# Two-layer model with spatial gating, latent attention, memory and feed-forward

A Trainium2 kernel in Tile, and a series of changes to it. Each change is traced through the code, then its result is given.

The kernel runs 256 tokens through two layers, splitting fp32 operands into high and low parts so that most products are three matmuls into PSUM. `gemm_fm` and `gemm_tm` stream weight chunks and run caller-supplied hooks between chunks; ScalarE and VectorE make the parts and drain the banks. `gemm_seven` forms a product by column halves in steps of two 128-row blocks: marked steps use seven block products, whose four side banks `combined` turns into results, while `collected` drains the four output banks. Inside it a manual schedule keeps PE, ScalarE, VectorE and SP in written order; elsewhere tracked tile dependencies order most of the work. In the first layer `total` gathers the feed-forward sum, is transposed by `turn` and by the DMAs queued in `pending`, and is added to the residual.

## The inputs

The reference program's inputs, by name, type and shape:

~~~text
x: float32 [1, 256, 2048]
mem: float32 [1, 256, 2048]
positions: int32 [1, 256]
g_mix: float32 [2, 2048]
g_ffn: float32 [2, 2048]
g_final: float32 [2048]
w_in_a: float32 [1, 2048, 3584]
g_v: float32 [1, 1536]
w_sp: float32 [1, 12, 128, 128]
b_sp: float32 [1, 12, 128]
g_kv: float32 [2048]
w_kv_a: float32 [2048, 576]
g_kv_lat: float32 [512]
w_in_b: float32 [1, 2048, 1024]
g_q_lat: float32 [1, 512]
w_uq: float32 [1, 512, 2304]
w_uk: float32 [1, 512, 12, 128]
w_uv: float32 [1, 512, 12, 128]
g_mem: float32 [2, 2048]
w_mem_kv: float32 [2, 2048, 1024]
w_out: float32 [2, 2048, 2048]
w_ffn_up: float32 [2, 2048, 11264]
conv_w: float32 [2, 3, 11264]
conv_b: float32 [2, 11264]
w_ffn_down: float32 [2, 5632, 2048]
~~~

## The kernel

This version passes the check below. Parts that the changes do not touch are left out, as marked.

~~~python
import math
from contextlib import ExitStack, nullcontext
import concourse.bass as bass
import concourse.tile as tile
from concourse import mybir
from concourse.masks import make_identity
F32 = mybir.dt.float32
F32R = mybir.dt.float32r
I32 = mybir.dt.int32
BF16 = mybir.dt.bfloat16
AF = mybir.ActivationFunctionType
ALU = mybir.AluOpType
AX = mybir.AxisListType
P = 128
D = 2048
S = 256
NB = D // P
GH = 12
GW = GH * 128
MH = 4
MW = 512
FF = 5632
FB = FF // P
QR = 512
KR = 512
ROPE = 64
HALF = ROPE // 2
THETA = 10000.0
EPS = 1e-6
FF_GROUPS = (4, 4, 3)
PLACE = 19
WARM = 7
SEVEN = (3, 5, 1)
BOTH = ((0, 1, 2, 3, 4, 6, 5, 7), (3, 5)), ((0, 1, 2, 4, 3, 6, 7, 5), (1, 3, 5))
FIRST = (((0, 1, 2, 3, 4, 5), (3,)),)
def exact_pieces(value, bits, count):
    pieces, rest = [], value
    for _ in range(count):
        e = math.floor(math.log2(rest)) if rest > 0 else 0
        q = 2.0 ** (e - bits + 1)
        p = math.floor(rest / q) * q
        pieces.append(p)
        rest -= p
        if rest <= 0:
            break
    return pieces
def two_pi_pieces(scale, bits, count):
    from fractions import Fraction
    digits = Fraction(
# ... lines 50 to 64 left out
class Pending(list):
    def some(self):
        for f in self.pop(0) if self else ():
            f()
    def ask(self, steps, counts):
        for n in counts:
            self.append(steps[:n])
            steps = steps[n:]
        assert not steps
class Turn:
    def __init__(self, nc, p, small, n):
        self.nc, self.p, self.n = nc, p, n
        self.small = small.rearrange("p (b n c) -> p b n c", b=4, c=32)
    def squares(self, first, count):
        src = self.p[:, first * P : (first + count) * P].rearrange("p (n b c) -> p n b c", n=count, b=4)
        self.nc.vector.transpose(self.small[:, :, first : first + count, :].rearrange("p b n c -> p n b c"), src)
    def place(self, q, b):
        lanes = lambda i: slice(32 * i, 32 * i + 32)
        out = self.p[lanes(b)].rearrange("p (n q c) -> p n q c", n=self.n, q=4)[:, :, q, :]
        self.nc.sync.dma_start(out=out, in_=self.small[lanes(q), b])
    def places(self):
        return [lambda q=q, b=b: self.place(q, b) for q in range(4) for b in range(4)]
class Kernel:
    def __init__(self, ctx, tc, t, out):
        self.tc, self.nc, self.t, self.out = tc, tc.nc, t, out
        self.ctx = ctx
        self.n = 0
        self.pending = Pending()
        pool = lambda name, bufs=1, **k: ctx.enter_context(tc.tile_pool(name=name, bufs=bufs, **k))
        self.cp = pool("cp")
        self.wp = pool("wp")
        self.ap = pool("ap")
        self.ps = pool("ps", 8, space=bass.MemoryType.PSUM)
    def uid(self, s):
        self.n += 1
        return f"{s}_{self.n}"
    def psum(self, dt=F32):
        return self.ps.tile([P, 512], dt, tag="ps", name=self.uid("ps"))
    def tmp(self, pool, shape, tag, bufs=2, dt=F32):
        return pool.tile(shape, dt, tag=tag, name=self.uid(tag), bufs=bufs)
    def chunk(self, src, nk, ncol, gains=None, twice=False, place=PLACE):
        nc, n = self.nc, nk * ncol
        raw = self.wp.tile([P, 1024], F32, tag="raw", name=self.uid("raw"), bufs=4)
        hi = self.wp.tile([P, 1088], F32R, tag="whi", name=self.uid("whi"), bufs=4)
        lo = self.wp.tile([P, 1088], F32R, tag="wlo", name=self.uid("wlo"), bufs=4)
# ... lines 110 to 129 left out
    def both_halves(self, src, gain):
        nc = self.nc
        raw = self.wp.tile([P, 1024], F32, tag="raw", name=self.uid("raw"), bufs=4)
        hi = self.wp.tile([P, 1088], F32R, tag="whi", name=self.uid("whi"), bufs=4)
        lo = self.wp.tile([P, 1088], F32R, tag="wlo", name=self.uid("wlo"), bufs=4)
# ... lines 135 to 137 left out
        def load(o, engine=nc.sync, c=slice(0, 512)):
            engine.dma_start(out=raw[:, o, c], in_=src[:, o, c])
        def parts(o, c=slice(0, 512)):
            nc.scalar.activation(hi[:, o, c], raw[:, o, c], AF.Copy, scale=gain)
            nc.vector.scalar_tensor_tensor(lo[:, o, c], raw[:, o, c], gain, hi[:, o, c].bitcast(F32), ALU.mult, ALU.subtract)
        return load, parts, hi, lo
    def rows(self, w, c0, ncol):
        v = w.rearrange("(k p) c -> p k c", p=P)
        return lambda k, nk: v[:, k : k + nk, c0 : c0 + ncol]
    def mm_fm(self, jobs):
# ... lines 148 to 151 left out
        for acc, wh, wl, x, first, last in jobs:
            mm(acc, wl, x[:, :S], start=False, stop=last)
    def gemm_fm(self, src, kbs, nblk, rhs, evict, nk=2, gain=None, hooks={}):
        banks = [self.psum() for _ in range(nblk // 2)]
        accs = [bank[:, i * S : (i + 1) * S] for bank in banks for i in range(2)]
        chunks = list(range(0, len(kbs), nk))
        for c0 in range(0, len(chunks), 2):
            jobs = []
            for c in chunks[c0 : c0 + 2]:
                g = None if gain is None else [gain(kbs[c + i]) for i in range(nk)]
                hi, lo = self.chunk(src(kbs[c], nk), nk, nblk * P, g)
                for b in range(nblk):
                    cols = slice(b * P, (b + 1) * P)
                    for i in range(nk):
                        kk = c + i
                        first = kk == 0 and b % 2 == 0
                        jobs.append((accs[b], hi[:, i, cols], lo[:, i, cols], rhs(kbs[kk]), first, kk == len(kbs) - 1 and b % 2 == 1))
            self.mm_fm(jobs)
            for c in range(c0, min(c0 + 2, len(chunks))):
                for f in hooks.get(c, ()):
                    f()
        for b, bank in enumerate(banks):
            evict(2 * b, bank.rearrange("p (b s) -> p b s", b=2))
    def mm_tm(self, acc, x, tb, wh, wl, first, last):
        mm = self.nc.tensor.matmul
        xh, xl = x[:, tb * P : (tb + 1) * P], x[:, S + tb * P : S + (tb + 1) * P]
# ... lines 178 to 180 left out
    def gemm_tm(self, src, nkb, ncol, lhs, evict, nk=2, gain=None, hooks={}, late=0):
        accs = [self.psum() for _ in range(3 if late else 2)]
        nch = nkb // nk
        order = lambda *engines: self.tc.manual_schedule(engines=set(engines)) if late else nullcontext()
        ET = mybir.EngineType
        def half(c, tb, hi, lo):
            for i in range(nk):
                k = c * nk + i
                self.mm_tm(accs[tb][:, :ncol], lhs(k), tb, hi[:, i, :], lo[:, i, :], k == 0, k == nkb - 1)
        def columns(c, hi, lo, h):
            s = slice(h * S, (h + 1) * S)
            for i in range(nk):
                k = c * nk + i
                self.mm_tm(accs[1 + h][:, :S], lhs(k), 1, hi[:, i, s], lo[:, i, s], k == 0, k == nkb - 1)
        kept = []
        with order(ET.PE):
            for c in range(nch):
                g = None if gain is None else [gain(c * nk + i) for i in range(nk)]
                hi, lo = self.chunk(src(c * nk, nk), nk, ncol, g, place=0)
                half(c, 0, hi, lo)
                if late and c < nch - late:
                    for h in range(2):
                        columns(c, hi, lo, h)
                elif not late:
                    half(c, 1, hi, lo)
                else:
                    kept.append((c, hi, lo))
                for f in hooks.get(c, ()):
                    f()
            with order(ET.DVE, ET.Activation):
                if late:
                    evict(0, accs[0])
                    for h in range(2):
                        for c, hi, lo in kept:
                            columns(c, hi, lo, h)
                        evict(1 + h, accs[1 + h])
                else:
                    for tb in range(2):
                        evict(tb, accs[tb])
    def raw_load(self, src):
        raw = self.wp.tile([P, 1024], F32, tag="raw", name=self.uid("raw"), bufs=4)
# ... lines 222 to 224 left out
    def weight_parts(self, raw):
        nc, n = self.nc, raw.shape[-1]
        hi, lo = (self.wp.tile([P, 1088], F32R, tag=tag, name=self.uid(tag), bufs=4)[:, :n] for tag in ("whi", "wlo"))
        nc.scalar.activation(hi, raw, AF.Copy)
        nc.vector.tensor_tensor(lo, raw, hi.bitcast(F32), ALU.subtract)
        view = lambda x: x.rearrange("p (k c) -> p k c", c=512)
        return view(hi), view(lo)
    def block_sums(self, pool, fp, hv):
        nc = self.nc
        sums = self.tmp(fp, [P, 2, S], "c", 3).rearrange("p a (b s) -> p (a b) s", b=2)
        a11, a21, a12, a22 = hv[:, 0, :P], hv[:, 0, P:], hv[:, 1, :P], hv[:, 1, P:]
        for i, (x, y, op) in enumerate(
            ((a21, a22, ALU.add), (sums[:, 0, :], a11, ALU.subtract), (a11, a21, ALU.subtract), (a12, sums[:, 1, :], ALU.subtract))
        ):
            nc.vector.tensor_tensor(sums[:, i, :], x, y, op)
        s7 = self.tmp(pool, [P, 2, 4, P], "s7", len(SEVEN), F32R)
        nc.scalar.activation(s7[:, 0], sums, AF.Copy)
        nc.vector.tensor_tensor(s7[:, 1], sums, s7[:, 0].bitcast(F32), ALU.subtract)
        return s7
    def three(self, acc, x, w, start=False, stop=False):
        mm = self.nc.tensor.matmul
        (xh, xl), (wh, wl) = x, w
        mm(acc, xh, wh, start=start, stop=False)
        mm(acc, xh, wl, start=False, stop=False)
        mm(acc, xl, wh, start=False, stop=stop)
    def gemm_seven(self, dn, passes, h, s7, total, fresh, pool, raw7):
        nc = self.nc
        sub = lambda o, a, b: nc.vector.tensor_tensor(o, a, b, ALU.subtract)
        add = lambda o, a, b: nc.vector.tensor_tensor(o, a, b, ALU.add)
        ET = mybir.EngineType
        steps = [(half, m) for half, (order, _) in enumerate(passes) for m in order]
        src = lambda i, c: self.rows(dn, (2 * steps[i][0] + c) * 512, 512)(2 * steps[i][1], 2)
        seven = lambda i: i < len(steps) and steps[i][1] in passes[steps[i][0]][1]
        begins, ends = ([passes[half][0][at] == m for half, m in steps] for at in (0, -1))
        heavy = [[i for i in range(len(steps)) if steps[i][0] == half and seven(i)] for half in range(len(passes))]
        blocks, early, ready = {}, {}, {}
        out, side = {}, {}
        def load(i):
            half, m = steps[i]
            if not seven(i):
                blocks[i] = [self.raw_load(src(i, c)) for c in range(2)]
                return
            raw = blocks[i] = raw7()
            row = lambda j: self.rows(dn, half * 1024, 1024)(2 * m + j, 1).rearrange("p k (c n) -> p (k c) n", c=2)
            nc.sync.dma_start(out=raw[:, 0:2, :], in_=row(0))
            for c in range(2):
                nc.sync.dma_start(out=raw[:, 3 - c, :], in_=row(1)[:, c, :])
        def differences(i):
            raw = blocks[i]
            early[i] = t13, t24 = [self.tmp(pool, [P, 4, S], "gate", 2).rearrange("p (a b) s -> p a (b s)", a=2) for _ in range(2)]
            def second():
                sub(t24[:, 0, :], raw[:, 2, :], t13[:, 0, :])
                sub(t24[:, 1, :], raw[:, 3, :], t24[:, 0, :])
            return [lambda: sub(t13, raw[:, 1:3, :], raw[:, 0:2, :]), second]
        def prepare(i, beside):
            raws = blocks.pop(i)
            if seven(i):
                flat = lambda x: x.rearrange("p a s -> p (a s)")
                raws = [raws[:, 0, :], flat(raws[:, 2:4, :])] + [flat(t) for t in early.pop(i)]
            ready[i] = []
            for w in raws:
                ready[i].append(self.weight_parts(w))
                if beside:
                    beside.pop(0)()
        def block(k, tb):
            return tuple(h[:, k, o + tb * P : o + tb * P + P] for o in (0, S))
        def products(i):
            half, m = steps[i]
            parts = ready.pop(i)
            pick = lambda w, j: (w[0][:, j, :], w[1][:, j, :])
            if begins[i]:
                for key in ((0, 0), (0, 1), (1, 0), (1, 1)):
                    out[key] = self.psum()
            if not seven(i):
                for c in range(2):
                    for tb in range(2):
                        corner = tb == c == 1 and seven(i + 1) and ends[i + 1]
                        for j in range(2):
                            first, last = begins[i] and j == 0, (ends[i] or corner) and j == 1
                            self.three(out[tb, c], block(2 * m + j, tb), pick(parts[c], j), first, last)
                return
            first, last = i == heavy[half][0], i == heavy[half][-1]
            if first:
                for key in (1, 5, 6, 7):
                    side[key] = self.psum()
            s = [(s7[m][:, 0, j, :], s7[m][:, 1, j, :]) for j in range(4)]
            b11, b2, t13, t24 = parts
            self.three(side[1], block(2 * m, 0), pick(b11, 0), first, last)
            self.three(out[0, 0], block(2 * m + 1, 0), pick(b2, 1), False, ends[i])
            self.three(out[0, 1], s[3], pick(b2, 0), False, ends[i])
            self.three(side[5], s[0], pick(t13, 0), first, last)
            self.three(side[7], s[2], pick(t13, 1), first, last)
            self.three(out[1, 0], block(2 * m + 1, 1), pick(t24, 1), False, ends[i])
            self.three(side[6], s[1], pick(t24, 0), first, last)
        def place(half, tb, c):
            c0 = (2 * half + c) * 512
            return total[:, tb, c0 : c0 + 512]
        def combined(half, p):
            to = {(tb, c): place(half, tb, c) for tb in range(2) for c in range(2)}
            direct = fresh and not ends[heavy[half][-1]]
            small = lambda tag: self.tmp(pool, [P, 2, S], tag, 2).rearrange("p a s -> p (a s)")
            t = {}
            def first():
                t[1] = to[0, 0] if direct else small("a")
                nc.scalar.activation(t[1], p[1], AF.Copy)
                t[6] = small("a")
                add(t[6], t[1], p[6])
            def row():
                t[5] = to[0, 1] if direct else small("hv")
                add(t[5], t[6], p[5])
            def column():
                t[7] = to[1, 0] if direct else small("hv")
                add(t[7], t[6], p[7])
            def corner():
                t[0] = to[1, 1] if direct else t[6]
                add(t[0], t[5], p[7])
            adds = [lambda k=k, at=at: add(to[at], to[at], t[k]) for k, at in ((1, (0, 0)), (5, (0, 1)), (7, (1, 0)), (0, (1, 1)))]
            return [first, row, column, corner], [] if direct else adds
        def collected(half, accs):
            order = ((0, 0), (0, 1), (1, 0), (1, 1))
            def one(at):
                o = place(half, *at)
                if fresh and ends[heavy[half][-1]]:
                    nc.scalar.activation(o, accs[at], AF.Copy)
                else:
                    add(o, o, accs[at])
            return [lambda at=at: one(at) for at in order]
        run = lambda fs: [f() for f in fs]
        now, outs, sums, rest = [], [], [], []
        with self.tc.manual_schedule(engines={ET.PE, ET.Activation, ET.DVE, ET.SP}):
            load(0)
            load(1)
            prepare(0, [])
            for i in range(len(steps)):
                half = steps[i][0]
                if i + 2 < len(steps):
                    load(i + 2)
                if i + 1 < len(steps):
                    beside = differences(i + 2) if seven(i + 2) else []
                    if outs:
                        beside, outs = outs, []
                    elif now:
                        beside, now = [lambda fs=now: run(fs)] + beside, []
                    prepare(i + 1, beside)
                    run(beside)
                    if half and i >= heavy[half][1]:
                        run(sums[:2])
                        sums = sums[2:]
                products(i)
                if i == heavy[half][-1]:
                    now, adds = combined(half, dict(side))
                    run(sums)
                    sums = adds
                if ends[i]:
                    outs = collected(half, dict(out))
            if seven(i):
# ... lines 381 to 383 left out
    def scaled(self, out, acc, r):
        self.nc.vector.tensor_tensor(out, acc, r.rearrange("p (o s) -> p o s", o=1).to_broadcast([P, 2, S]), ALU.mult)
# ... lines 386 to 393 left out
    def split_gain(self, hl, x, g):
        nc = self.nc
        nc.scalar.activation(hl[:, :S], x, AF.Copy, scale=g)
        nc.vector.scalar_tensor_tensor(hl[:, S:], x, g, hl[:, :S].bitcast(F32), ALU.mult, ALU.subtract)
    def rstd(self, out, sums, n, pool, tag):
        nc = self.nc
        shape = list(out.shape)
# ... lines 401 to 414 left out
    def constant_product(self, left, hl):
# ... lines 416 to 418 left out
        return acc
    def square_add(self, ssum, x, first, pool):
        nc = self.nc
        q = self.tmp(pool, [P, 2, S], "sq", 2)
# ... lines 423 to 428 left out
    def constants(self):
        nc, cp = self.nc, self.cp
        self.ones = cp.tile([P, P], F32, name="ones")
        nc.vector.memset(self.ones, 1.0)
        self.ones_r = cp.tile([P, P], F32R, name="ones_r")
        nc.vector.tensor_copy(self.ones_r, self.ones)
        self.kept_gains = cp.tile([P, NG], F32, name="gains")
# ... lines 436 to 439 left out
        self.cT = cp.tile([P, 2, 4, FB * 2], F32, name="cT")
# ... lines 441 to 443 left out
    def masks(self):
        nc, cp = self.nc, self.mb
        self.ident = cp.tile([P, P], F32, name="ident")
        make_identity(nc, self.ident)
        self.keep = cp.tile([P, P], F32, name="keep")
# ... lines 449 to 453 left out
        self.fold = cp.tile([P, P], F32R, name="fold")
        for h in range(2):
            nc.vector.tensor_tensor(self.fold[:, h * ROPE : (h + 1) * ROPE], i2[:, 0, :], i2[:, 1, :], ALU.add)
        self.mask = cp.tile([P, 3 * P], F32, name="mask")
# ... lines 458 to 463 left out
    def keep_gains(self):
        self.nc.vector.tensor_copy(self.kept_gains, self.gT)
        self.gT = self.kept_gains
    def gain(self, name, k):
        c = self.g[name] + k
        return self.gT[:, c : c + 1]
    def rope_tables(self, la):
        nc, t, cp = self.nc, self.t, self.cp
        pi = la.tile([P, S], I32, name="pos_i")
        nc.sync.dma_start(out=pi, in_=t["positions"].rearrange("(o s) -> o s", o=1).to_broadcast([P, S]))
        rows = la.tile([P, 96], F32, name="rope_rows")
        for i, v in enumerate(INV_FREQ):
            q, e = divmod(i, 16)
            nc.gpsimd.memset(rows[:, 32 * q : 32 * q + 32].rearrange("p (a e) -> p a e", a=2)[:, :, e], v)
        for a in range(2):
            nc.gpsimd.memset(rows[:, 64 + 16 * a : 80 + 16 * a], 1.0 if a else -1.0)
        turned = la.tile([P, 96], F32, name="rope_turned")
        nc.vector.transpose(turned, rows)
        inv = la.tile([P, 1], F32, name="inv")
        for b in range(4):
            lanes = slice(32 * b, 32 * b + 32)
            nc.gpsimd.tensor_copy(inv[lanes], turned[lanes, 32 * (b % 2) : 32 * (b % 2) + 1])
        sign = turned[:, 64:65]
        pos, k = (self.tmp(la, [P, 2, S], "u", 2) for _ in range(2))
        ang, sn = pos[:, 1, :], k[:, 1, :]
        pos, k = pos[:, 0, :], k[:, 0, :]
        nc.vector.tensor_copy(pos, pi)
        nc.vector.tensor_scalar(ang, pos, inv, None, ALU.mult)
        magic = 12582912.0
        for scale, pieces in ((4096.0, two_pi_pieces(4096, 7, 9)), (1.0, two_pi_pieces(1, 10, 5))):
            nc.vector.tensor_scalar(k, ang, 1.0 / (2 * math.pi * scale), magic, ALU.mult, ALU.add)
            nc.vector.tensor_scalar(k, k, magic, None, ALU.subtract)
            for p in pieces:
                nc.vector.scalar_tensor_tensor(ang, k, -p, ang, ALU.mult, ALU.add)
        nc.vector.tensor_scalar(ang, ang, 3.1415925, -3.1415925, ALU.min, ALU.max)
        nc.scalar.activation(sn, ang, AF.Sin)
        nc.scalar.activation(k, ang, AF.Sin, scale=0.5)
        nc.vector.tensor_tensor(k, k, k, ALU.mult)
        self.cosT = self.mb.tile([P, S], F32, name="cosT")
        self.sinT = self.mb.tile([P, S], F32, name="sinT")
        nc.vector.tensor_scalar(self.cosT, k, -2.0, 1.0, ALU.mult, ALU.add)
        nc.vector.tensor_scalar(self.sinT, sn, sign, None, ALU.mult)
    def squares(self, total, x, h, pool):
        nc = self.nc
        x = x[:, 4 * h : 4 * h + 4, :]
        if h == 0:
            nc.scalar.activation(total, x, AF.Square)
            return
        sq = self.tmp(pool, [P, 4, S], "sq4", 2)
        nc.scalar.activation(sq, x, AF.Square)
        nc.vector.tensor_tensor(total, total, sq, ALU.add)
    def both_sums(self, total, pool):
        nc = self.nc
        ssum = self.tmp(pool, [P, S], "ssum0", 2)
# ... lines 518 to 522 left out
        return acc
    def column_rstd(self, acc, rt, pool, one_pass):
        self.rstd(rt, acc[:, S : S + 2], D, self.cp, "rt")
        if not one_pass:
# ... lines 527 to 545 left out
    def start(self):
        nc, t, tc = self.nc, self.t, self.tc
        self.x = self.ap.tile([P, NB, S], F32, name="xT")
        self.xhl = self.operand_blocks()
        mhl = self.ap.tile([P, NB, 512], F32R, tag="big", name=self.uid("memhl"))
        self.kT = [self.mk.tile([P, MH, 2 * S], F32R, name="kT0"), self.mb.tile([P, MH, S], F32, name="kT1")]
        self.mv = [pool.tile([P, 2, MW], F32, name=self.uid("mv")) for pool in (self.mk, self.mb)]
        self.rt = self.cp.tile([P, 2], F32, name="rt0")
        self.rb = self.tmp(self.cp, [P, S], "rbc", 2)
        with tc.tile_pool(name="st", bufs=1) as st:
            self.gp = st
            first = st.tile([P, NG + NB * S], F32, name="memT")
            self.gT = first[:, :NG]
            mT = first[:, NG:].rearrange("p (k s) -> p k s", k=NB)
            mrt = st.tile([P, 2], F32, name="mrt")
            mrb = st.tile([P, S], F32, name="mrb")
            mparts = st.tile([P, 4, S], F32, name="mparts")
            xparts = st.tile([P, 4, S], F32, name="xparts")
            def mem(k, n, engine=nc.sync):
                cols = slice(NG + k * S if k else 0, NG + (k + n) * S)
                engine.dma_start(out=first[:, cols], in_=t["mem"][:, cols])
            def load(h):
                k = slice(4 * h, 4 * h + 4)
                nc.sync.dma_start(out=self.x[:, k, :], in_=t["x"][:, k, :])
            def operand(h):
                for k in range(2 * h, 2 * h + 2):
                    self.split_gain(self.xhl(k, 1)[:, 0, :], self.x[:, k, :], self.gain("g_mix", k))
            call = lambda f, *a: lambda: f(*a)
            sums = lambda x, parts, *hs: [call(self.squares, parts, x, h, st) for h in hs]
            kept = {}
            def ask(name, parts):
                kept[name] = self.both_sums(parts, st)
            def columns(name, rt):
                kept[name + "d"] = self.column_rstd(kept[name], rt, st, name == "m")
            def rows(name, rb):
                self.row_rstd(rb, kept[name + "d"], name == "m")
            k0 = {}
# ... lines 583 to 588 left out
            def key_parts(b):
                self.split_pair(self.kT[0][:, b : b + 2, :], k0[b])
            def ev(l, tb, acc):
                nc.scalar.activation(self.mv[l][:, tb, :], acc, AF.Copy, scale=mrt[:, tb : tb + 1])
# ... lines 593 to 664 left out
            self.gemm_tm(self.rows(w[1], 0, MW), NB, MW, m, lambda tb, acc: ev(1, tb, acc), gain=g, hooks=hooks[1])
    def memory_scores(self, l, h, q, pool, p):
        nc = self.nc
        acc = self.psum()
# ... lines 669 to 689 left out
    def memory_out(self, l, h, pT, hl):
        nc, v = self.nc, self.mv[l]
        o = self.psum()
        for mb in range(2):
            nc.tensor.matmul(o[:, :S], v[:, mb, h * P : (h + 1) * P], pT[:, mb * S : (mb + 1) * S], start=mb == 0, stop=mb == 1)
        self.split(hl[:, GH + h, :], o[:, :S])
    def add_residual(self, j, acc):
        x = self.x[:, j : j + 2, :]
        self.nc.vector.tensor_tensor(x, acc, x, ALU.add)
    def operand_blocks(self):
        parts = [self.ap.tile([P, NB // 2, 512], F32R, tag=f"xhl{i}", name=self.uid("xhl")) for i in range(2)]
        return lambda k, n: parts[k // 8][:, k % 8 : k % 8 + n, :]
    def new_hl(self):
        self.xhl = self.operand_blocks()
        self.ssum = self.tmp(self.cp, [P, S], "ssum", 2)
    def next_operand(self, j, gain):
        x = self.x[:, j : j + 2, :]
        if gain is None:
            self.split_pair(self.xhl(j, 2), x)
        else:
            for i in range(2):
                self.split_gain(self.xhl(j + i, 1)[:, 0, :], x[:, i, :], gain(j + i))
        self.square_add(self.ssum, x, j == 0, self.mb)
    def w_out(self, l, hl, order, hooks={}):
        self.new_hl()
        def group(g):
            def evict(b, acc):
                self.add_residual(4 * g + b, acc)
                self.next_operand(4 * g + b, lambda j: self.gain("g_ffn", l * NB + j))
# ... lines 719 to 721 left out
    def ffn(self, l, sums, total, fresh, raw7, after=None, hooks={}, tokens=None):
# ... lines 723 to 727 left out
        with self.tc.tile_pool(name=self.uid("ff"), bufs=1) as fp:
            g0, rest = 0, []
            for part, ng in enumerate(FF_GROUPS):
                last = part == len(FF_GROUPS) - 1
                s7 = {}
                h = self.ap.tile([P, NB, 512], F32R, tag="big", name=self.uid("h"))
# ... lines 734 to 744 left out
                for g in range(g0, g0 + ng):
# ... lines 746 to 749 left out
                    def ev(b, acc):
                        c = conv(FB + 4 * g + b, acc)
                        hv = self.tmp(fp, [P, 2, S], "hv", 2)
                        nc.vector.tensor_tensor(hv, gate[:, b : b + 2, :], c, ALU.mult)
                        j = 4 * (g - g0) + b
                        self.split_pair(h[:, j : j + 2, :], hv)
                        if j // 2 in (SEVEN if not last else () if l == 0 else FIRST[0][1]):
                            s7[j // 2] = self.block_sums(sums, fp, hv)
                    ks = list(range(NB))
                    pinned = self.tc.manual_schedule(engines={mybir.EngineType.SP}) if fresh and last else nullcontext()
                    extra = [dict(hooks.get((g, i), {})) for i in range(2)]
                    for c in range(len(rest) // 2):
                        extra[0][c] = rest[2 * c : 2 * c + 2] + extra[0].get(c, [])
                    rest = []
                    with pinned:
                        self.gemm_fm(self.rows(up, g * 512, 512), ks, 4, lambda k: xhl(k, 1)[:, 0, :], eg, hooks=first if g == 0 else extra[0])
                        self.gemm_fm(self.rows(up, FF + g * 512, 512), ks, 4, lambda k: xhl(k, 1)[:, 0, :], ev, hooks=extra[1])
                if last and l == 0:
                    self.new_hl()
                dn = down[g0 * 512 : (g0 + ng) * 512]
                if not last:
                    rest = self.gemm_seven(dn, BOTH, h, s7, total, fresh and part == 0, fp, raw7)
                    g0 += ng
                    continue
                if tokens is not None:
                    for f in self.gemm_seven(dn, FIRST, h, s7, total, False, fp, raw7):
                        f()
                    for j in range(2):
                        for tb in range(2):
                            tokens(j, tb, None, last)
                for j in range(0 if tokens is None else 2, 4):
                    src = self.rows(dn, j * 512, 512)
                    if tokens is not None:
                        self.gemm_tm(
                            src, 4 * ng, 512, lambda k: h[:, k, :], lambda tb, acc: tokens(j, tb, acc, last), late=3 if last and j == 3 else 0
                        )
# ... lines 786 to 792 left out
    def layer_a(self):
        nc, t, tc = self.nc, self.t, self.tc
        w, xhl, rt, rb = t["w_in_a"][0], self.xhl, self.rt, self.rb
        x = lambda k: xhl(k, 1)[:, 0, :]
        ks = list(range(NB))
        with ExitStack() as ctx:
            la = ctx.enter_context(tc.tile_pool(name="la", bufs=1))
            vn = la.tile([P, 2, GW], F32, name="vn")
            vs = la.tile([P, 2, 3], F32, name="vs")
            zhooks = ({2: [lambda: self.rope_tables(la)]}, {}, {})
            for c in range(3):
                def evz(tb, acc):
                    cols = slice(c * 512, (c + 1) * 512)
                    nc.scalar.activation(vn[:, tb, cols], acc, AF.Gelu, scale=rt[:, tb : tb + 1])
                    nc.scalar.activation(acc, vn[:, tb, cols], AF.Square, accum_out=vs[:, tb, c : c + 1])
                self.gemm_tm(self.rows(w, GW + c * 512, 512), NB, 512, x, evz, hooks=zhooks[c])
            vt = la.tile([P, 2], F32, name="vt")
            vr = la.tile([P, 2], F32, name="vr")
            nc.vector.tensor_reduce(vt, vs, AX.X, ALU.add)
            self.rstd(vr, vt, GW, self.cp, "rt")
            for tb in range(2):
                nc.vector.tensor_scalar(vn[:, tb, :], vn[:, tb, :], vr[:, tb : tb + 1], None, ALU.mult)
            qm = la.tile([P, MH, 2 * S], F32R, name="qm")
            wT, bb = (self.tmp(la, [P, MH * 512], tag, 1)[:, :GW].rearrange("p (g t) -> p g t", g=GH) for tag in ("turned", "square"))
            def spatial_weights():
                nc.sync.dma_start(out=bb, in_=t["b_sp"][0].rearrange("(o g) t -> o g t", o=1).to_broadcast([P, GH, P]))
# ... lines 819 to 838 left out
            hl = self.ap.tile([P, NB, 512], F32R, tag="big", name=self.uid("mainhl"))
            pm, small = (self.tmp(la, [P, MH * 512], tag, 1) for tag in ("turned", "square"))
            turned = Turn(nc, pm, small, 4 * MH)
            def scores(h):
                view = pm[:, 512 * h : 512 * (h + 1)].rearrange("p (m a c) -> p a m c", m=2, a=2)
                self.memory_scores(0, h, qm[:, h, :], la, view)
            def out(h):
                self.memory_out(0, h, pm[:, 512 * h : 512 * (h + 1)], hl)
            each = lambda f, *hs: [lambda h=h: f(h) for h in hs]
            mhooks = {2: each(scores, 0, 1), 4: each(scores, 2, 3) + [lambda: turned.squares(0, 8)]}, {0: [lambda: turned.squares(8, 8)]}, {5: each(out, *range(MH))}
            for c in range(3):
                def eu(b, acc):
                    g = 4 * c + b
                    u = self.tmp(la, [P, 2, S], "u", 2)
                    self.scaled(u, acc, rb)
                    nc.scalar.activation(u, u, AF.Gelu)
                    u4 = u.rearrange("p g (n t) -> p g n t", n=2)
                    v4 = vn[:, :, g * P : (g + 2) * P].rearrange("p n (g t) -> p g n t", g=2)
                    nc.vector.tensor_tensor(u4, u4, v4, ALU.mult)
                    self.split_pair(hl[:, g : g + 2, :], u)
# ... lines 859 to 863 left out
    def layer_b(self):
# ... lines 865 to 873 left out
        with tc.tile_pool(name="lb", bufs=1) as lb:
            ctx = ExitStack()
            qhl = lb.tile([P, 4, 512], F32R, name="qhl")
            chl = lb.tile([P, 4, 512], F32R, name="chl")
            krs = lb.tile([P, 2, S], F32R, name="krs")
            qm = lb.tile([P, MH, S], F32, name="qm1")
            lt = ctx.enter_context(tc.tile_pool(name="lt", bufs=1))
            def latent(name):
                lat = lt.tile([P, 4, S], F32, name=name)
                sums = lt.tile([P, S], F32, name=name + "s")
                def evict(b, acc):
                    self.scaled(lat[:, b : b + 2, :], acc, rb)
                    self.square_add(sums, lat[:, b : b + 2, :], b == 0, self.mb)
                def finish(dst, n, gain):
                    r = self.tmp(lt, [P, S], "lr", 2)
                    self.rstd_bc(r, sums, n)
# ... lines 890 to 905 left out
            kr = lt.tile([P, S], F32, name="kr")
            krhl = lt.tile([P, 2 * S], F32R, name="krhl")
# ... lines 908 to 919 left out
            def em(b, acc):
                self.scaled(qm[:, b : b + 2, :], acc, rb)
            hooks = {2: [rotary_key], 5: [lambda: fq(qhl, QR, "g_q_lat")]}
            self.gemm_fm(self.rows(w, QR, MW), ks, MH, x, em, gain=gm, hooks=hooks)
            hl = self.ap.tile([P, NB, 512], F32R, tag="big", name=self.uid("mainhl"))
            scratch = self.ap.tile([P, NB * 256], F32, tag="xhl0", name="scratch")
            v = scratch[:, :GW]
            values_hl = self.ap.tile([P, NB * 256], F32R, tag="xhl1", name="values_hl")
# ... lines 928 to 940 left out
            lp = ctx.enter_context(tc.tile_pool(name="lp", bufs=1))
            wuq = t["w_uq"][0]
            wuk = t["w_uk"][0].rearrange("r h n -> r (h n)")
            HD = 128 + ROPE
# ... lines 945 to 965 left out
            def keys(pr):
                kn[pr] = self.tmp(lp, [P, 2, S], "kn", 2)
                def ev(b, acc):
                    nc.scalar.activation(kn[pr][:, b : b + 2, :], acc, AF.Copy)
                self.gemm_fm(self.rows(wuk, pr * 256, 256), list(range(4)), 2, lambda k: chl[:, k, :], ev, nk=4)
            def scores(h):
                pr, j = divmod(h, 2)
                sc = self.psum()
# ... lines 974 to 996 left out
                pa[h] = p
            def turn(h):
                p = pa.pop(h)
                acc = self.psum()
# ... lines 1001 to 1016 left out
            memory = Turn(nc, pm, lp.tile([P, MH * 512], F32, name="small"), 4 * MH)
            def mscores(h):
                self.memory_scores(1, h, qm[:, h, :], lp, pm[:, 512 * h : 512 * (h + 1)].rearrange("p (m a c) -> p a m c", m=2, a=2))
            def mout(h):
                self.memory_out(1, h, pm[:, 512 * h : 512 * (h + 1)], hl)
# ... lines 1022 to 1044 left out
    def first_ffn(self):
        nc, tc = self.nc, self.tc
        with tc.tile_pool(name="sums", bufs=1) as sp:
            total = sp.tile([P, 2, D], F32, name="total")
            small = {}
            turned = total.rearrange("p a d -> p (a d)").rearrange("p (j s) -> p j s", j=NB)
            def turn(a, i):
                if a == 0:
                    small[a, i] = self.tmp(sp, [P, 1024], "s7", len(SEVEN))
                elif i == 0:
                    both = self.tmp(sp, [P, 2, 1024], "raw7", 1)
                    small[1, 0], small[1, 1] = both[:, 0, :], both[:, 1, :]
                src = total[:, a, 1024 * i : 1024 * (i + 1)]
                tc.keep_in_program_order(nc.vector.transpose(small[a, i], src))
            def place(a, i, q, b):
                lanes = lambda k: slice(32 * k, 32 * k + 32)
                c0 = a * P + 32 * b
                src = small[a, i][lanes(b)].rearrange("p (j q c) -> p j q c", q=4, c=32)[:, :, q, :]
                nc.sync.dma_start(out=turned[lanes(q), 8 * i : 8 * i + 8, c0 : c0 + 32], in_=src)
            def ask():
                order = [(a, i, q, b) for i in range(2) for a in range(2) for q in range(4) for b in range(4)]
                self.pending.ask([call(place, *at) for at in order], [2] * 32)
            def add(j):
                x = self.x[:, j : j + 4, :]
                tc.keep_in_program_order(nc.vector.tensor_tensor(x, x, turned[:, j : j + 4, :], ALU.add))
            call = lambda f, *a: lambda: f(*a)
            hooks = {
                (8, 0): {0: [call(turn, 0, 0)], 4: [call(turn, 1, 0)]},
                (8, 1): {0: [call(turn, 0, 1)], 1: [call(turn, 1, 1)], 2: [ask]},
                (10, 0): {2 * i: [call(add, 4 * i)] for i in (0, 1)},
                (10, 1): {6 + i: [call(add, 8 + 4 * i)] for i in (0, 1)},
            }
            self.ffn(0, sp, total, True, lambda: self.tmp(sp, [P, 4, 512], "raw7", 1), after=lambda j: self.next_operand(j, None), hooks=hooks)
    def run(self):
        nc, tc, t = self.nc, self.tc, self.t
        self.constants()
        with tc.tile_pool(name="mb", bufs=1) as self.mb:
            with tc.tile_pool(name="mk", bufs=1) as self.mk:
                ET = mybir.EngineType
# ... lines 1084 to 1088 left out
        with tc.tile_pool(name="fin", bufs=1) as fin, tc.tile_pool(name="sums", bufs=1) as sums_pool:
            xt = fin.tile([P, 2, D], F32, name="xt")
            sums = fin.tile([P, 2, 5], F32, name="fsums")
            r = fin.tile([P, 2], F32, name="froot")
            half = fin.tile([P, 1], F32, name="fexp")
# ... lines 1094 to 1097 left out
            def gains():
                gb.append(slot())
                nc.sync.dma_start(out=gb[0][:, :D], in_=t["g_final"].rearrange("(o d) -> o d", o=1).to_broadcast([P, D]))
            def turn(j, a):
                src = self.x[:, j : j + 8, a * P : (a + 1) * P].rearrange("p j (b c) -> p j b c", b=4)
                dst = small[:, :, a, j : j + 8, :].rearrange("p b j c -> p j b c")
                tc.keep_in_program_order(nc.vector.transpose(dst, src))
            def place(q, b):
                lanes = lambda i: slice(32 * i, 32 * i + 32)
                out = xt[lanes(b)].rearrange("p a d -> p (a d)").rearrange("p (j q c) -> p j q c", j=2 * NB, q=4)[:, :, q, :]
                tc.keep_in_program_order(nc.sync.dma_start(out=out, in_=small[lanes(q), b].rearrange("p a j c -> p (a j) c")))
            one = lambda x, tb: x[:, tb : tb + 1]
            def add(tb, c, acc, n, last, scaled=True):
                o = xt[:, tb, c]
                if acc is not None:
                    nc.vector.tensor_tensor(o, acc, o, ALU.add)
                if not last:
                    return
                junk = self.tmp(fin, [P, 512], "fjunk", 2)[:, : c.stop - c.start]
                nc.vector.tensor_tensor_reduce(
                    junk, o, o, 1.0 / D, EPS if n == 0 else sums[:, tb, n - 1 : n], ALU.mult, ALU.add, sums[:, tb, n : n + 1]
                )
                if scaled:
                    nc.vector.tensor_tensor(o, o, gb[0][:, c], ALU.mult)
            def root(tb, n):
                nc.gpsimd.tensor_tensor(one(r, tb), sums[:, tb, n : n + 1], half, ALU.pow)
            def both(tb, c):
                y = xt[:, tb, c]
                nc.vector.scalar_tensor_tensor(y, y, one(r, tb), gb[0][:, c], ALU.mult, ALU.mult)
            def scale(tb, c):
                y = xt[:, tb, c]
                nc.vector.tensor_scalar(y, y, one(r, tb), None, ALU.mult)
            def scale_act(tb, c):
                y = xt[:, tb, c]
                nc.scalar.activation(y, y, AF.Copy, scale=one(r, tb))
            def store(engine, tb, c):
                engine.dma_start(out=self.out[0, tb * P : (tb + 1) * P, c], in_=xt[:, tb, c])
            def tokens(j, part, acc, last):
                c0 = j * 512
                if not (last and j == 3):
# ... lines 1138 to 1166 left out
INV_FREQ = [float(1.0 / (THETA ** (2.0 * i / ROPE))) for i in range(HALF)]
GAINS = (("g_mem", 32), ("g_mix", 32), ("g_ffn", 32), ("g_kv", 16), ("g_v", 12), ("g_kv_lat", 4), ("g_q_lat", 4))
NG = -(-sum(n for _, n in GAINS) // 16) * 16
_INS = ["g_final", "w_in_a", "b_sp", "w_kv_a", "w_in_b", "w_uq", "w_uk", "w_uv", "w_mem_kv", "w_out", "w_ffn_up", "w_ffn_down"]
# ... lines 1171 to 1191 left out
def kernel(**inputs):
# ... lines 1193 to 1196 left out
    for name, a in laid_out(inputs).items():
        arrays[f"in_{name}"] = a
        t[name] = nc.dram_tensor(f"in_{name}", a.shape, mybir.dt.from_np(a.dtype), kind="ExternalInput").ap()
    out = nc.dram_tensor("out_y", (1, S, D), F32, kind="ExternalOutput").ap()
# ... lines 1201 to 1205 left out
~~~

## The check

Each version is built for the chip and then run in the instruction-level simulator with its race detector on. The run must end, and the outputs must be finite and agree with the reference within bounds. A version can fail by a data race (a PSUM bank conflict among them), a semaphore race, a deadlock, NaN or inf, wrong values, a read of memory that it has not written, or a refusal by the build. The simulator fills memory that was never written with NaN and refuses most reads of bytes that still belong to an earlier tile. Tile gives a tile its slot at its first write; tiles of one tag take their slots in the order in which the code first writes them, while other ready work may be reordered; a deadlock over slots is found when the kernel is built.

## Change 1, to the kernel above

~~~diff
--- before.py
+++ after.py
@@ -325,7 +325,7 @@
             small = lambda tag: self.tmp(pool, [P, 2, S], tag, 2).rearrange("p a s -> p (a s)")
             t = {}
             def first():
-                t[1] = to[0, 0] if direct else small("a")
+                t[1] = to[0, 0] if fresh else small("a")
                 nc.scalar.activation(t[1], p[1], AF.Copy)
                 t[6] = small("a")
                 add(t[6], t[1], p[6])
~~~

In combined, the change places t[1] in to[0, 0] whenever fresh is set, instead of only when direct is set, and leaves the other three results and adds under direct. Two things are to be checked: whether the value in t[1] survives collected's write of the same half until adds uses it, and whether the (0, 0) entry of adds sums two separately held values.

`fresh` reaches `gemm_seven` as `fresh and part == 0`, and `BOTH` gives 16 steps. In half 0 the last marked step is 6 and `ends[6]` is false, so `direct` equals `fresh` and nothing differs. In half 1 the marked steps are 9, 12 and 15, and `ends[15]` is true, so `direct` is false. There `t[1]` is now `place(1, 0, 0)`, that is `total[:, 0, 1024:1536]`, and `first` copies `p[1]` into it. For `at = (0, 0)`, `collected` runs `nc.scalar.activation(o, accs[at], AF.Copy)` on the same columns. The later copy erases what the other left, so `t[1]` has no storage of its own.

`adds` is still handed out for this half. Its entry for k = 1 is `add(to[at], to[at], t[k])`, and both operands name the same 512 columns. It doubles what lies there: twice `accs[0, 0]` or twice `p[1]`, where the block needs their sum.

The other three entries read separate `small` tiles. Tokens 0 to 127 carry a finite but wrong block into the residual.

Verdict: it gives wrong values.

Result: the version gave wrong values.

~~~text
output 0 (1, 256, 2048): relative error 2.011e-01 (under 2e-2 is asked for); farthest at (0, 104, 522): 1.7439740896224976 for 0.05307849124073982
~~~

## Change 2, to the kernel above

~~~diff
--- before.py
+++ after.py
@@ -1061,18 +1061,18 @@
                 c0 = a * P + 32 * b
                 src = small[a, i][lanes(b)].rearrange("p (j q c) -> p j q c", q=4, c=32)[:, :, q, :]
                 nc.sync.dma_start(out=turned[lanes(q), 8 * i : 8 * i + 8, c0 : c0 + 32], in_=src)
-            def ask():
-                order = [(a, i, q, b) for i in range(2) for a in range(2) for q in range(4) for b in range(4)]
-                self.pending.ask([call(place, *at) for at in order], [2] * 32)
+            def ask(i):
+                order = [(a, i, q, b) for a in range(2) for q in range(4) for b in range(4)]
+                self.pending.ask([call(place, *at) for at in order], [2] * 16)
             def add(j):
                 x = self.x[:, j : j + 4, :]
                 tc.keep_in_program_order(nc.vector.tensor_tensor(x, x, turned[:, j : j + 4, :], ALU.add))
             call = lambda f, *a: lambda: f(*a)
             hooks = {
-                (8, 0): {0: [call(turn, 0, 0)], 4: [call(turn, 1, 0)]},
-                (8, 1): {0: [call(turn, 0, 1)], 1: [call(turn, 1, 1)], 2: [ask]},
+                (8, 0): {0: [call(turn, 0, 0)], 4: [call(turn, 1, 0)], 7: [call(ask, 0)]},
+                (8, 1): {0: [call(turn, 0, 1)], 2: [call(turn, 1, 1)], 4: [call(ask, 1)]},
                 (10, 0): {2 * i: [call(add, 4 * i)] for i in (0, 1)},
-                (10, 1): {6 + i: [call(add, 8 + 4 * i)] for i in (0, 1)},
+                (10, 1): {2 * i: [call(add, 4 * i)] for i in (2, 3)},
             }
             self.ffn(0, sp, total, True, lambda: self.tmp(sp, [P, 4, 512], "raw7", 1), after=lambda j: self.next_operand(j, None), hooks=hooks)
     def run(self):
~~~

The change splits ask into one request per i, issues the first at the end of (8, 0), and moves turn(1, 1) and the later add hooks. Two things are to be checked: whether every place DMA into turned is issued before the add that reads its columns, and whether turn(0, 1) and turn(1, 1) read total before any place DMA overwrites their source.

Between an `ask` and the adds, `gemm_fm` runs rounds of two `chunk` calls and one `mm_fm`, four rounds per call, all with the same code. In the kernel above, 32 groups get 18 rounds before `add(8)` and 11 before `add(0)`. Here they get 4 + 8 + 4 + 3 = 19 and 4 + 8 + 1 = 13, so every place still precedes the add that reads it.

`turned` is `total` flattened into 16 rows of 256. The places with i = 0 write rows 0 to 7, which are all 2048 columns of `total[:, 0, :]`. `turn(0, 1)` reads `total[:, 0, 1024:2048]` at hook 0 of (8, 1). `ask(0)` now stands at hook 7 of (8, 0), so a whole round lies between them, and 32 groups in 18 equal rounds means that a round takes groups.

The first group alone writes 64 columns of each of rows 0 to 7 in partitions 0 to 31; rows 4 to 7 are that source. The transpose waits for those DMAs and copies already placed data. `turn(1, 1)` precedes `ask(1)` and is safe, but `small[0, 1]` is wrong.

Verdict: it gives wrong values.

Result: the version gave wrong values.

~~~text
output 0 (1, 256, 2048): relative error 2.017e-01 (under 2e-2 is asked for); farthest at (0, 19, 1131): 1.514171838760376 for -0.8769349455833435
~~~

## Change 3, to the kernel above

This one passes the check and is taken as given; a later change starts from it.

~~~diff
--- before.py
+++ after.py
@@ -84,6 +84,20 @@
         self.nc.sync.dma_start(out=out, in_=self.small[lanes(q), b])
     def places(self):
         return [lambda q=q, b=b: self.place(q, b) for q in range(4) for b in range(4)]
+class Parts:
+    def __init__(self, whole):
+        self.whole, self.used, self.at, self.turns = whole, 0, {}, {}
+    def tile(self, shape, dt, tag, name, bufs):
+        n = math.prod(shape[1:])
+        if tag not in self.at:
+            self.at[tag], self.turns[tag] = self.used, 0
+            self.used += n * bufs
+            assert self.used <= self.whole.shape[1]
+        first = self.at[tag] + self.turns[tag] % bufs * n
+        self.turns[tag] += 1
+        part = self.whole[:, first : first + n]
+        names = "abcd"[: len(shape) - 1]
+        return part.rearrange(f"p ({' '.join(names)}) -> p {' '.join(names)}", **dict(zip(names, shape[1:])))
 class Kernel:
     def __init__(self, ctx, tc, t, out):
         self.tc, self.nc, self.t, self.out = tc, tc.nc, t, out
~~~

## Change 4, on top of change 3

~~~diff
--- before.py
+++ after.py
@@ -33,6 +33,7 @@
 SEVEN = (3, 5, 1)
 BOTH = ((0, 1, 2, 3, 4, 6, 5, 7), (3, 5)), ((0, 1, 2, 4, 3, 6, 7, 5), (1, 3, 5))
 FIRST = (((0, 1, 2, 3, 4, 5), (3,)),)
+GATE = (((0, 1, 2, 3, 4, 6, 5, 7), (3, 5)),)
 def exact_pieces(value, bits, count):
     pieces, rest = [], value
     for _ in range(count):
@@ -243,15 +244,15 @@
         nc.vector.tensor_tensor(lo, raw, hi.bitcast(F32), ALU.subtract)
         view = lambda x: x.rearrange("p (k c) -> p k c", c=512)
         return view(hi), view(lo)
-    def block_sums(self, pool, fp, hv):
+    def block_sums(self, pool, fp, hv, bufs=(len(SEVEN), 3)):
         nc = self.nc
-        sums = self.tmp(fp, [P, 2, S], "c", 3).rearrange("p a (b s) -> p (a b) s", b=2)
+        sums = self.tmp(fp, [P, 2, S], "c", bufs[1]).rearrange("p a (b s) -> p (a b) s", b=2)
         a11, a21, a12, a22 = hv[:, 0, :P], hv[:, 0, P:], hv[:, 1, :P], hv[:, 1, P:]
         for i, (x, y, op) in enumerate(
             ((a21, a22, ALU.add), (sums[:, 0, :], a11, ALU.subtract), (a11, a21, ALU.subtract), (a12, sums[:, 1, :], ALU.subtract))
         ):
             nc.vector.tensor_tensor(sums[:, i, :], x, y, op)
-        s7 = self.tmp(pool, [P, 2, 4, P], "s7", len(SEVEN), F32R)
+        s7 = self.tmp(pool, [P, 2, 4, P], "s7", bufs[0], F32R)
         nc.scalar.activation(s7[:, 0], sums, AF.Copy)
         nc.vector.tensor_tensor(s7[:, 1], sums, s7[:, 0].bitcast(F32), ALU.subtract)
         return s7
@@ -261,7 +262,7 @@
         mm(acc, xh, wh, start=start, stop=False)
         mm(acc, xh, wl, start=False, stop=False)
         mm(acc, xl, wh, start=False, stop=stop)
-    def gemm_seven(self, dn, passes, h, s7, total, fresh, pool, raw7):
+    def gemm_seven(self, dn, passes, h, s7, total, fresh, pool, raw7, work={}):
         nc = self.nc
         sub = lambda o, a, b: nc.vector.tensor_tensor(o, a, b, ALU.subtract)
         add = lambda o, a, b: nc.vector.tensor_tensor(o, a, b, ALU.add)
@@ -301,7 +302,7 @@
                 if beside:
                     beside.pop(0)()
         def block(k, tb):
-            return tuple(h[:, k, o + tb * P : o + tb * P + P] for o in (0, S))
+            return tuple(h(k)[:, o + tb * P : o + tb * P + P] for o in (0, S))
         def products(i):
             half, m = steps[i]
             parts = ready.pop(i)
@@ -381,6 +382,7 @@
                         beside, now = [lambda fs=now: run(fs)] + beside, []
                     prepare(i + 1, beside)
                     run(beside)
+                    run(work.get(i, []))
                     if half and i >= heavy[half][1]:
                         run(sums[:2])
                         sums = sums[2:]
@@ -782,11 +784,11 @@
                     self.new_hl()
                 dn = down[g0 * 512 : (g0 + ng) * 512]
                 if not last:
-                    rest = self.gemm_seven(dn, BOTH, h, s7, total, fresh and part == 0, fp, raw7)
+                    rest = self.gemm_seven(dn, BOTH, lambda k: h[:, k, :], s7, total, fresh and part == 0, fp, raw7)
                     g0 += ng
                     continue
                 if tokens is not None:
-                    for f in self.gemm_seven(dn, FIRST, h, s7, total, False, fp, raw7):
+                    for f in self.gemm_seven(dn, FIRST, lambda k: h[:, k, :], s7, total, False, fp, raw7):
                         f()
                     for j in range(2):
                         for tb in range(2):
@@ -813,13 +815,25 @@
             la = ctx.enter_context(tc.tile_pool(name="la", bufs=1))
             vn = la.tile([P, 2, GW], F32, name="vn")
             vs = la.tile([P, 2, 3], F32, name="vs")
-            zhooks = ({2: [lambda: self.rope_tables(la)]}, {}, {})
-            for c in range(3):
-                def evz(tb, acc):
-                    cols = slice(c * 512, (c + 1) * 512)
-                    nc.scalar.activation(vn[:, tb, cols], acc, AF.Gelu, scale=rt[:, tb : tb + 1])
-                    nc.scalar.activation(acc, vn[:, tb, cols], AF.Square, accum_out=vs[:, tb, c : c + 1])
-                self.gemm_tm(self.rows(w, GW + c * 512, 512), NB, 512, x, evz, hooks=zhooks[c])
+            call = lambda f, *a: lambda: f(*a)
+            whole = self.ap.tile([P, NB * 512], F32, tag="big", name="gate_parts")
+            parts, sums = Parts(whole), Parts(self.tmp(la, [P, MH * 512], "turned", 1, F32R))
+            s7 = {}
+            def gate_sums(m):
+                v = self.tmp(parts, [P, 2, S], "v", 1)
+                for i in range(2):
+                    nc.scalar.activation(v[:, i, :], self.x[:, 2 * m + i, :], AF.Copy, scale=self.gain("g_mix", 2 * m + i))
+                s7[m] = self.block_sums(sums, parts, v, (2, 1))
+            def gelu(tb, c, acc=None):
+                o = vn[:, tb, c * 512 : (c + 1) * 512]
+                nc.scalar.activation(o, o if acc is None else acc, AF.Gelu, scale=rt[:, tb : tb + 1])
+                acc = self.psum() if acc is None else acc
+                nc.scalar.activation(acc, o, AF.Square, accum_out=vs[:, tb, c : c + 1])
+            work = {0: [call(gate_sums, GATE[0][1][0])], 3: [call(gate_sums, GATE[0][1][1])]}
+            rest = self.gemm_seven(w[:, GW : GW + 1024], GATE, x, s7, vn, True, parts, lambda: self.tmp(parts, [P, 4, 512], "raw7", 1), work)
+            rest += [call(gelu, tb, c) for c in range(2) for tb in range(2)]
+            zhooks = {i: rest[2 * i : 2 * i + 2] for i in range(4)}
+            self.gemm_tm(self.rows(w, GW + 1024, 512), NB, 512, x, lambda tb, acc: gelu(tb, 2, acc), hooks=zhooks)
             vt = la.tile([P, 2], F32, name="vt")
             vr = la.tile([P, 2], F32, name="vr")
             nc.vector.tensor_reduce(vt, vs, AX.X, ALU.add)
@@ -859,7 +873,7 @@
             def out(h):
                 self.memory_out(0, h, pm[:, 512 * h : 512 * (h + 1)], hl)
             each = lambda f, *hs: [lambda h=h: f(h) for h in hs]
-            mhooks = {2: each(scores, 0, 1), 4: each(scores, 2, 3) + [lambda: turned.squares(0, 8)]}, {0: [lambda: turned.squares(8, 8)]}, {5: each(out, *range(MH))}
+            mhooks = {2: each(scores, 0, 1) + [lambda: self.rope_tables(la)], 4: each(scores, 2, 3) + [lambda: turned.squares(0, 8)]}, {0: [lambda: turned.squares(8, 8)]}, {5: each(out, *range(MH))}
             for c in range(3):
                 def eu(b, acc):
                     g = 4 * c + b
~~~

The change computes two of layer_a's three gate column blocks with gemm_seven under GATE, using Parts scratch and later gelu calls, and moves rope_tables into mhooks. Two things are to be checked: whether each Parts view is last read before its region of gate_parts is rewritten, and whether the combined steps held in now run before collected's adds read vn.

`parts` hands out "v" 512, "c" 512, "raw7" 2048, "gate" 2048 and "a" 1024 of 8192 columns. "raw7" is filled by `load(3)` at step 1 and by `load(6)` at step 4; `prepare` reads the first filling for the last time at step 2. "gate" is written at steps 1 and 4 and read at steps 2 and 5. "v" and "c" are written and read inside `gate_sums`, called at steps 0 and 3. Every view is finished with before it is rewritten.

`GATE` has eight steps and marks 3 and 6. After step 6 `now` holds the four functions of `combined`. The loop takes them up only at `elif now:`, under `if i + 1 < len(steps)`, which is false at step 7; `if seven(i):` is false there too, because m = 7 is not in (3, 5).

`ends[6]` is false, so `collected` gives four `add(o, o, accs[at])`. These, then the four functions of `combined`, fill the eight places of `zhooks`. The first add reads `vn[:, 0, 0:512]`, which nothing has written, so the simulator refuses it; a chip would add stale bytes.

Verdict: it reads memory that it has not written, or goes out of bounds.

Result: the version read memory that it had not written, or went out of bounds.

~~~text
RuntimeError: Attempt to read data for sbuf tensor vn_1093 (id: 143) accessed memory that's potentially conflicting with
  - memT_102 (line 573, 
~~~

## Change 5, to the kernel above

~~~diff
--- before.py
+++ after.py
@@ -757,10 +757,7 @@
                             s7[j // 2] = self.block_sums(sums, fp, hv)
                     ks = list(range(NB))
                     pinned = self.tc.manual_schedule(engines={mybir.EngineType.SP}) if fresh and last else nullcontext()
-                    extra = [dict(hooks.get((g, i), {})) for i in range(2)]
-                    for c in range(len(rest) // 2):
-                        extra[0][c] = rest[2 * c : 2 * c + 2] + extra[0].get(c, [])
-                    rest = []
+                    extra = [hooks.get((g, i), {}) for i in range(2)]
                     with pinned:
                         self.gemm_fm(self.rows(up, g * 512, 512), ks, 4, lambda k: xhl(k, 1)[:, 0, :], eg, hooks=first if g == 0 else extra[0])
                         self.gemm_fm(self.rows(up, FF + g * 512, 512), ks, 4, lambda k: xhl(k, 1)[:, 0, :], ev, hooks=extra[1])
@@ -768,7 +765,7 @@
                     self.new_hl()
                 dn = down[g0 * 512 : (g0 + ng) * 512]
                 if not last:
-                    rest = self.gemm_seven(dn, BOTH, h, s7, total, fresh and part == 0, fp, raw7)
+                    self.gemm_seven(dn, BOTH, h, s7, total, fresh and part == 0, fp, raw7)
                     g0 += ng
                     continue
                 if tokens is not None:
~~~

The change discards the list that gemm_seven returns for the non-last parts of ffn and gives the next part's gemm_fm calls only the caller's hooks. Two things are to be checked: whether all of the second half's results reach total without that list, and whether every block of total is written before a later gemm_seven or turn reads it.

In `BOTH`, step 15 is the last marked step of half 1 and also ends it. `now, adds = combined(half, dict(side))` and `outs = collected(half, dict(out))` are therefore made after `products(15)`, as lists of functions. The loop calls such functions only in a later step, mostly under `if i + 1 < len(steps)`, and there is no step 16. The caller's `extra[0]` called those that `gemm_seven` returned, two per chunk, and the diff removes that. Of half 1, only `collected`'s (1, 1) and (0, 0) functions run, under the `if seven(i):` after the loop; its other results never reach `total`.

Columns 0 to 1023 do hold: in the fresh call `combined` writes them at step 7 and `collected` adds at step 8, so part 1's half 0 and `turn(0, 0)` and `turn(1, 0)` read written data. Of columns 1024 to 2047, `total[:, 0, 1536:2048]` and `total[:, 1, 1024:1536]` had their first write in the discarded `nc.scalar.activation(o, accs[at], AF.Copy)`, and part 1 discards the same functions of its own half 1 as well.

At hook 0 of (8, 1), `turn(0, 1)` transposes `total[:, 0, 1024:2048]`. Nothing has written columns 1536 to 2047 of it since an earlier tile held them, so the read is refused; on a chip part of the sum would be missing.

Verdict: it reads memory that it has not written, or goes out of bounds.

Result: the version read memory that it had not written, or went out of bounds.

~~~text
RuntimeError: Attempt to read data for sbuf tensor total_3871 (id: 455) accessed memory that's potentially conflicting with
  - kT0_93 (line 551, 
~~~
